# A change to a kernel

A Trainium2 kernel in raw Bass. Each change is traced through the code before it is run; then its result is given, and at the end why.

## The inputs

From the reference program:

~~~python
D_MODEL = 1024
BATCH = 1
SEQ = 256
DEPTH = 1
NORM_EPS = 1e-5
GLA_HEADS = 4
GLA_DK = 128
GLA_DV = 256
GLA_GATE_RANK = 16
GLA_TAU = 16.0
GLA_CHUNK = 64
SWA_Q_HEADS = 16
SWA_KV_HEADS = 2
SWA_GROUP = SWA_Q_HEADS // SWA_KV_HEADS
SWA_HEAD_DIM = 64
SWA_WINDOW = 128
ROPE_THETA = 10000.0
N_EXPERTS = 32
TOP_K = 4
D_FF = D_MODEL
SWIGLU_LIMIT = 7.0
SWIGLU_ALPHA = 1.702
MOE_BLOCK = 256
SPLIT_SIZES = (
    GLA_HEADS * GLA_DK,
    GLA_HEADS * GLA_DK,
    GLA_HEADS * GLA_DV,
    GLA_HEADS * GLA_DV,
    GLA_GATE_RANK,
    SWA_Q_HEADS * SWA_HEAD_DIM,
    SWA_KV_HEADS * SWA_HEAD_DIM,
    SWA_KV_HEADS * SWA_HEAD_DIM,
    D_MODEL,
    D_MODEL,
)
D_IN = sum(SPLIT_SIZES)
kernel_name = "hybrid_gla_swa_sink_moe"
_drawn_inputs = setup_inputs
def setup_inputs(seed: int = 0) -> dict:
    key = jax.random.key(seed)
    ks = jax.random.split(key, 20)
    f32 = jnp.float32
    L = DEPTH
    def nrm(k, shape, scale):
        return jax.random.normal(k, shape, f32) * scale
    return {
        "x": nrm(ks[0], (BATCH, SEQ, D_MODEL), 1.0),
        "g_mix": 1.0 + nrm(ks[1], (L, D_MODEL), 0.02),
        "w_in": nrm(ks[2], (L, D_MODEL, D_IN), D_MODEL ** -0.5),
        "b_in": nrm(ks[3], (L, D_IN), 0.02),
        "w_gla_gate": nrm(ks[4], (L, GLA_GATE_RANK, GLA_HEADS * GLA_DK), GLA_GATE_RANK ** -0.5),
        "b_gla_gate": nrm(ks[5], (L, GLA_HEADS * GLA_DK), 0.5),
        "g_gla_head": 1.0 + nrm(ks[6], (L, GLA_DV), 0.02),
        "w_gla_out": nrm(ks[7], (L, GLA_HEADS * GLA_DV, D_MODEL), (GLA_HEADS * GLA_DV) ** -0.5),
        "sinks": nrm(ks[8], (L, SWA_Q_HEADS), 1.0),
        "w_swa_out": nrm(ks[9], (L, SWA_Q_HEADS * SWA_HEAD_DIM, D_MODEL), (SWA_Q_HEADS * SWA_HEAD_DIM) ** -0.5),
        "w_out": nrm(ks[10], (L, D_MODEL, D_MODEL), D_MODEL ** -0.5),
        "g_ffn": 1.0 + nrm(ks[11], (L, D_MODEL), 0.02),
        "w_router": nrm(ks[12], (L, D_MODEL, N_EXPERTS), D_MODEL ** -0.5),
        "b_router": nrm(ks[13], (L, N_EXPERTS), 0.01),
        "w_e1": nrm(ks[14], (L, N_EXPERTS, D_MODEL, 2 * D_FF), D_MODEL ** -0.5),
        "b_e1": nrm(ks[15], (L, N_EXPERTS, 2 * D_FF), 0.01),
        "w_e2": nrm(ks[16], (L, N_EXPERTS, D_FF, D_MODEL), D_FF ** -0.5),
        "b_e2": nrm(ks[17], (L, N_EXPERTS, D_MODEL), 0.01),
        "g_final": 1.0 + nrm(ks[18], (D_MODEL,), 0.02),
    }
def setup_inputs(seed=0):
    import zlib
    import numpy as np
    out = dict(_drawn_inputs(seed))
    spreads = {}
    factors = {'g_gla_head': 3.36, 'sinks': 3.502, 'b_e1': 8.0, 'b_e2': 8.0, 'g_final': 2.907}
    for name, (base, spread) in spreads.items():
        noise = np.random.default_rng([zlib.crc32(name.encode()), seed]).standard_normal(out[name].shape)
        drawn = base * np.exp(spread * noise) if base else spread * noise
        out[name] = __import__('jax').numpy.asarray(drawn.astype(out[name].dtype))
    for name, factor in factors.items():
        out[name] = (out[name] * factor).astype(out[name].dtype)
    return out
~~~

## The kernel

This version passes the check below. Parts that the changes do not touch are left out, as marked.

~~~python
from contextlib import ExitStack
import numpy as np
import concourse.bass as bass
from concourse import mybir
ALU = mybir.AluOpType
ACT = mybir.ActivationFunctionType
F32 = mybir.dt.float32
F32R = mybir.dt.float32r
BF16 = mybir.dt.bfloat16
U32 = mybir.dt.uint32
I32 = mybir.dt.int32
AX_X = mybir.AxisListType.X
P = 128
D = 1024
SEQ = 256
TT = SEQ // P
KT = D // P
EPS = 1e-5
GH, GDK, GDV = 4, 128, 256
# ... lines 20 to 22 left out
RANK = 16
QH, HD = 16, 64
# ... lines 25 to 27 left out
HG = 4
NGRP = QH // HG * TT
NEG = -1e30
NE = 32
TOPK = 4
SLOTS = 64
PASSES = SEQ // SLOTS
# ... lines 35 to 37 left out
BW = 512
# ... lines 39 to 56 left out
KH = KT // 2
# ... lines 58 to 61 left out
NPJ = 3
C_GMIX, C_BQ, C_BK, C_BGA, C_BGB, C_BGATE, C_GFFN, C_BLR = 0, 8, 12, 16, 24, 32, 36, 44
NCV = 45
R_SINK, R_HEAD, R_ROUTER = 0, 16, 272
NROW = 304
# ... lines 67 to 96 left out
def program(nc, x, wblk, wskv, wgate, cv, rows, brow, tab, wrout, be1, be2, gfin, wexp, out):
    with ExitStack() as ctx:
# ... lines 99 to 103 left out
        with ExitStack() as rounded:
            slots_R = [rounded.enter_context(nc.sbuf_tensor(f"slot{n}_R", [P, SLOTW], F32R)) for n in range(NSLOT)]
            HT_R, GV_R, GR_R = [
                rounded.enter_context(nc.sbuf_tensor(name + "_R", shapes[name], F32R)) for name in ("HT", "GV", "GR")]
            rounded.enter_context(nc.sbuf_tensor("not_rounded", [P, 3 * D], F32R))
            SQ_R, SQR_R = [
                rounded.enter_context(nc.sbuf_tensor(name + "_R", shapes[name], F32R)) for name in ("SQ", "SQR")]
# ... lines 111 to 114 left out
        GRX = sb("GRX", [P, 5 * D])
        GR = GRX[:, 0:2 * D].rearrange("p (i d) -> p i d", i=TT)
        EXT1 = GRX[:, D:5 * D]
        X = GRX[:, 2 * D:4 * D].rearrange("p (i d) -> p i d", i=TT)
# ... lines 119 to 122 left out
        SIG = sb("SIG", [P, D])
# ... lines 124 to 128 left out
        ROW = sb("ROW", [P, NROW])
        TAB = sb("TAB", [P, NTAB])
        WR = sb("WR", [P, KT, NE])
# ... lines 132 to 142 left out
        WG = in_tail(GH * GDK)
# ... lines 144 to 168 left out
        S_CNT, S_CMP, S_NP = small(152, 1), small(153, PASSES), small(157, 1)
# ... lines 170 to 175 left out
        HTL, HTL_R = (slot(HTL_SLOT, r).rearrange("p (k t) -> p k t", k=KT) for r in (False, True))
        qT = feature(SQ)
        HT2 = (HT_R[:], HTL_R)
# ... lines 179 to 217 left out
        PS = ctx.enter_context(nc.psum_tensor("PS", [P, 8, 512], F32))
        def bk(b, w=512, p=P):
            return PS[0:p, b, 0:w]
        x_in, ident_in, tab_in, cv_in, row_in = sem("x_in"), sem("ident_in"), sem("tab_in"), sem("cv_in"), sem("row_in")
        wg_in, wr_in, be1_in, be2_in, gfin_in = sem("wg_in"), sem("wr_in"), sem("be1_in"), sem("be2_in"), sem("gfin_in")
        unit_in = [sem(f"unit_in{q}") for q in range(len(W_SLOTS))]
        hi_ready = sem("hi_ready")
        lo_v, lo_p = sem("lo_v"), sem("lo_p")
        first_used = sem("first_used")
        bias_in = [sem(f"bias_in{q}") for q in range(2)]
        pj_full = [sem(f"pj_full{b}") for b in range(NPJ)]
        pj_free = [sem(f"pj_free{b}") for b in range(NPJ)]
        ssq0, var0, sd0 = sem("ssq0"), sem("var0"), sem("sd0")
        diag_ready, rsr_full, xt_full, ht_raw, ht_hi, ht_ready = (
            sem("diag_ready"), sem("rsr_full"), sem("xt_full"), sem("ht_raw"), sem("ht_hi"), sem("ht_ready"))
# ... lines 233 to 239 left out
        gr_sig, gr_ready, gr_last = sem("gr_sig"), sem("gr_ready"), sem("gr_last")
# ... lines 241 to 247 left out
        rsp_in, rsp_ready, rsb_full, grs_ready = sem("rsp_in"), sem("rsp_ready"), sem("rsb_full"), sem("grs_ready")
# ... lines 249 to 255 left out
        resid_done, cnt_read = sem("resid_done"), sem("cnt_read")
# ... lines 257 to 271 left out
        def w_unit(u, rounded=False):
            return slot(W_SLOTS[w_slot(u)], rounded)[:, 0:unit_width(u)]
        def h_unit(u, rounded=False):
            return slot(H_SLOTS[(u - (NU - len(H_SLOTS))) % len(H_SLOTS)], rounded)[:, 0:unit_width(u)]
        def unit_width(u):
            return KH * (SKVW if BLOCKS[u // 2] == "skv" else BW)
        def by_pool(u):
            return u % 2 == 1 or u == 18
        def split_done(eng, u):
            n = sum(by_pool(m) == by_pool(u) for m in range(u + 1))
            eng.wait_ge(lo_p if by_pool(u) else lo_v, n + by_pool(u))
            if u == 0:
                eng.wait_ge(lo_p, 1)
# ... lines 285 to 292 left out
        def multiplied(eng, u):
            if u % 2 == 0:
                eng.wait_ge(first_used, u // 2 + 1)
            elif BLOCKS[u // 2] == "skv":
                eng.wait_ge(lr_full, 1)
            else:
                eng.wait_ge(pj_full[u % NPJ], u // NPJ + 1)
# ... lines 300 to 302 left out
        def _(sp):
            for i in range(TT):
                sp.dma_start(X[:, i, :], x[i * P:(i + 1) * P, :]).then_inc((x_in, x_in1)[i], 16)
            def bias(n):
                sp.dma_start(BRW[:, n % 2, :], brow[n:n + 1, :].partition_broadcast(P)).then_inc(bias_in[n % 2], 16)
            def first_chunk(c):
                s, dst = slot_of(c)
                if c == 0:
                    sp.wait_ge(gla_o, GH)
                    sp.wait_ge(sw_out, NGRP)
                if EARLY <= c < NCHUNK:
                    for n in (2 * s, 2 * s + 1):
                        if n in W_SLOTS:
                            multiplied(sp, NU - len(W_SLOTS) + W_SLOTS.index(n))
                        elif n in H_SLOTS:
# ... lines 318 to 320 left out
            for u in range(NU):
                if u >= len(W_SLOTS):
                    multiplied(sp, u - len(W_SLOTS))
                if BLOCKS[u // 2] == "skv":
                    sp.dma_start(w_unit(u), wskv[u % 2]).then_inc(unit_in[w_slot(u)], 16)
                else:
                    sp.dma_start(w_unit(u), wblk[u - 2 * (u >= 6)]).then_inc(unit_in[w_slot(u)], 16)
# ... lines 328 to 366 left out
            for i in range(TT):
                sp.wait_ge(out_ready, i + 1)
                sp.dma_start(out[i * P:(i + 1) * P, BW:D], OUTB[:, i, BW:D]).then_inc(out_done, 16)
# ... lines 370 to 373 left out
        @block.gpsimd
        def _(pool):
            nc.gpsimd.memset(PTG[:], 0.0).then_inc(gla_zero, 1)
            pool.wait_ge(hi_ready, 1)
# ... lines 378 to 386 stand in the diff
                pool.wait_ge(gr_sig, u - 13)
                nc.gpsimd.tensor_tensor(part, part, SIG[:, m * BW:(m + 1) * BW], ALU.mult).then_inc(gr_half, 1)
                pool.wait_ge(gr_half, u - 13)
                pv = part.rearrange("p (h d) -> p h d", h=2)
                nc.gpsimd.tensor_tensor(pv, pv, ROW[:, R_HEAD:R_HEAD + GDV].unsqueeze(1).broadcast_to([P, 2, GDV]),
                                        ALU.mult).then_inc(gr_ready, 1)
            for u in range(NU):
                if u == 21:
                    gr_finish(16)
                if by_pool(u):
                    pool.wait_ge(hi_ready, u + 1)
                    quarter = unit_width(u) // 4
                    for n in range(4):
                        part = slice(n * quarter, (n + 1) * quarter)
# ... lines 401 to 406 stand in the diff
                    nc.gpsimd.tensor_copy(TRIB[:, 0, :], TAB[:, T_TRI:T_TRI + P]).then_inc(tri_ready, 1)
                    nc.gpsimd.memset(TRIB[:, 1, :], 1.0).then_inc(tri_ready, 1)
                if u in (19, 20):
                    gr_finish(u - 5)
# ... lines 411 to 414 left out
            for q in range(2 * TT):
# ... lines 416 to 419 left out
                nc.gpsimd.tensor_tensor(left, x_part, hi, ALU.subtract).then_inc(rest1, 1)
                pool.wait_ge(xp2, q + 1)
                nc.gpsimd.tensor_tensor(lo, left, mid, ALU.subtract).then_inc(xp3, 1)
            pool.wait_ge(chunk_used, HELD)
            pool.dma_start(GF, gfin.partition_broadcast(P)).then_inc(gfin_in, 16)
        @block.tensor
        def _(pe):
            mm = nc.tensor.matmul
# ... lines 428 to 430 left out
            for a in range(4):
# ... lines 432 to 435 left out
                if a == 1:
                    pe.wait_ge(diag_ready, TT)
                    for i in range(TT):
                        last = mm(PS[:, 3, i * P:(i + 1) * P], TAB[:, T_ONE:T_ONE + P], DIAG[:, i * P:(i + 1) * P],
# ... lines 440 to 448 left out
            def dense(i, hooks={}):
                name = BLOCKS[i]
                token = name in TOKEN_MAJOR
                src = {"gl": OA2, "sw": OB2, "wo": MIX2}.get(name[:2], HT2)
                w = KVW if name == "skv" else BW
                width = SKVW if name == "skv" else BW
                banks = []
                for kh in range(2):
                    u = 2 * i + kh
                    split_done(pe, u)
                    ws = (h_unit(u, True), w_unit(u, True))
                    if name[:2] == "wo":
                        pe.wait_ge(mix_lo, 2 * (kh + 1))
                    def chain(dst, left, right):
                        for k in range(KH):
                            for a, b in ((0, 0), (1, 0), (0, 1)):
                                last = mm(dst, left(k, a), right(k, b), start=(kh == 0 and k == 0 and a + b == 0 and first),
                                          stop=(kh == 1 and k == KH - 1 and b == 1), skip_group_check=True)
                        return last
                    for half in range(2):
                        if kh == 0:
                            banks.append(pj_bank())
                        b = banks[half]
                        first = True
                        if token:
                            last = chain(bk(b, w), lambda k, p: src[p][:, KH * kh + k, half * P:(half + 1) * P],
                                         lambda k, p: ws[p][:, k * width:k * width + w])
                        else:
                            for f in range(2):
                                first = f == 0
                                c = (2 * half + f) * P
                                last = chain(PS[:, b, f * SEQ:(f + 1) * SEQ], lambda k, p: ws[p][:, k * width + c:k * width + c + P],
                                             lambda k, p: src[p][:, KH * kh + k, :])
                        if kh == 1:
                            last.then_inc(pj_full[b], 1)
                        elif half == 1 and name != "skv":
                            last.then_inc(first_used, 1)
                        if half == 1 and name == "skv":
                            first = True
                            last = chain(PS[:, 3, 0:SEQ], lambda k, p: ws[p][:, k * width + KVW:(k + 1) * width],
                                         lambda k, p: src[p][:, KH * kh + k, :])
                            last.then_inc(lr_full if kh else first_used, 1)
                        for step in hooks.get((kh, half), ()):
                            step()
            def transpose16(get_src, full):
                for a in range(4):
                    for q in range(4):
                        k, i = 2 * a + q // 2, q % 2
                        last = nc.tensor.transpose(PS[:, 4 + a, q * P:(q + 1) * P], get_src(i, k), ident)
# ... lines 498 to 522 stand in the diff
            def gate_input():
                pe.wait_ge(lr_ready, 1)
                pe.wait_ge(wg_in, 16)
                for h in range(GH):
                    last = mm(PS[:, 6 + h // 2, (h % 2) * SEQ:(h % 2 + 1) * SEQ], WG[0:RANK, h * GDK:(h + 1) * GDK],
                              LRT[0:RANK, :], start=True, stop=True)
# ... lines 529 to 540 left out
            def scores(n):
                i, g4 = n // (NGRP // TT), n % (NGRP // TT)
# ... lines 543 to 549 left out
                for hh in range(HG):
                    h = HG * g4 + hh
                    p0 = (h % 2) * HD
                    last = mm(PS[:, 4 + hh % 2, (hh // 2) * SEQ:(hh // 2) * SEQ + ns],
# ... lines 554 to 556 left out
            def probs_t(n):
                i = n // (NGRP // TT)
# ... lines 559 to 567 left out
            def values(n):
                i, g4 = n // (NGRP // TT), n % (NGRP // TT)
# ... lines 570 to 574 left out
                for hh in range(HG):
                    for st in range(i + 1):
                        last = mm(PS[:, 3, hh * HD:(hh + 1) * HD], PTS[:, n % 2, hh, st * P:(st + 1) * P],
                                  KVRAW[:, st, P + kv * HD:P + (kv + 1) * HD], start=(st == 0), stop=(st == i))
                last.then_inc(sw_o, 1)
            def swa_slot(n):
                def run(n=n):
                    if 0 <= n - 2 < NGRP:
                        values(n - 2)
                    if 0 <= n - 1 < NGRP:
                        probs_t(n - 1)
                    if n < NGRP:
# ... lines 587 to 593 left out
            def attention_t():
                pe.wait_ge(sw_out, NGRP)
# ... lines 596 to 638 left out
            def new_x_t(n):
                for i in range(TT):
                    evacuated(pe, 2 * (NB - 2 + n) + i)
                    for k in range(KH * n, KH * (n + 1)):
# ... lines 643 to 646 left out
            def logits(n):
                if n == 0:
                    pe.wait_ge(xnT_ready, 2)
                for k in range(KH * n, KH * (n + 1)):
                    if k % 2 == 0:
                        pe.wait_ge(xnT_ready, k // 2 + 1)
                    for i in range(TT):
                        last = mm(PS[:, 4 + i, 0:NE], xnT[:, k, i * P:(i + 1) * P], WR[:, k, :],
                                  start=(k == 0), stop=(k == KT - 1))
                return last
            pe.wait_ge(wr_in, 16)
            dense(NB - 1, {(0, 1): [lambda: new_x_t(0)], (1, 0): [lambda: logits(0)]})
            def residual(i, n):
                return mm(bk(2 * i + n), ident, X[:, i, n * BW:(n + 1) * BW], start=True, stop=True, skip_group_check=True)
# ... lines 661 to 669 left out
            mm(PS[:, 4, 0:NE], tri, MK[:, 0, :], start=True, stop=True)
            mm(PS[:, 4, NE:2 * NE], tri, MK[:, 1, :], start=True, stop=False)
            mm(PS[:, 4, NE:2 * NE], ones, MK[:, 0, :], start=False, stop=True)
            mm(PS[:, 4, 2 * NE:3 * NE], ones, MK[:, 0, :], start=True, stop=False)
            mm(PS[:, 4, 2 * NE:3 * NE], ones, MK[:, 1, :], start=False, stop=True).then_inc(rank_full, 1)
            def gather_scale():
                for n in range(3 * TT):
                    last = mm(PS[:, 5, SEQ:SEQ + SLOTS], RSP[:, n % TT, n // TT, :], SEL[:, n % TT, :],
                              start=(n == 0), stop=(n == 3 * TT - 1))
                last.then_inc(rsb_full, 1)
            def gather():
                for k in range(KT):
                    for n in range(3 * TT):
                        last = mm(PS[:, 7, k * SLOTS:(k + 1) * SLOTS], XP[n // TT][:, n % TT, k * P:(k + 1) * P],
                                  SEL[:, n % TT, :], start=(n == 0), stop=(n == 3 * TT - 1))
                last.then_inc(xg_full, 1)
            def scatter(i):
                for n in range(2):
                    rows = slice(n * SLOTS, (n + 1) * SLOTS)
                    last = mm(bk(2 * i + n), SELT[rows, i * P:(i + 1) * P], Y[rows, :],
                              start=False, stop=True, skip_group_check=True)
                return last
            def both_halves(b, lhsT, rhs, start, stop):
                for g in range(2):
                    last = mm(PS[g * SLOTS:(g + 1) * SLOTS, b, :], lhsT, rhs[:, g * 512:(g + 1) * 512],
# ... lines 695 to 698 left out
            gather_scale()
            pe.wait_ge(xp2, 2 * TT)
            pe.wait_ge(xp3, 2 * TT)
            gather()
# ... lines 703 to 708 stand in the diff
                def chunk(c):
                    n = j * CH + c
                    s, data = slot_of(n) if first and n < NCHUNK else refill(n)
                    if first and n < NCHUNK:
                        pe.wait_ge(slot_in[s], 16)
                    elif first and n < HELD:
# ... lines 715 to 722 left out
                for n in range(2):
                    both_halves(4 + n, SELE, BE1[:, n * D:(n + 1) * D], True, False)
                pe.wait_ge(xt_ready, e + 1)
                for c in range(CH1):
                    w = chunk(c)
                    for kk in range(2):
                        k = 2 * c + kk
                        for n in range(2):
                            last = both_halves(4 + n, XT[:, k, :], w[:, (2 * kk + n) * D:(2 * kk + n + 1) * D],
                                               False, k == KT - 1)
                    if c == 0:
                        pe.wait_ge(y_ready, e + 1)
                        for g in range(2):
                            last = mm(PS[g * SLOTS:(g + 1) * SLOTS, 6, :], SELE, BE2[:, g, :], start=True, stop=False)
# ... lines 737 to 752 left out
                for c in range(CH2):
                    w = chunk(CH1 + c)
                    for kk in range(4):
                        f = 4 * c + kk
                        o = (2 * (f % 4) + f // 4) * SLOTS
                        last = both_halves(6, AT[:, o:o + SLOTS], w[:, kk * D:(kk + 1) * D],
# ... lines 759 to 774 left out
        def _(act):
            fn = nc.scalar.activation
            steps = [0]
            def link(ins):
                steps[0] += 1
                ins.then_inc(act_step, 1)
                act.wait_ge(act_step, steps[0])
            def split(u):
# ... lines 783 to 785 left out
                fn(h_unit(u, True), w_unit(u), ACT.Copy).then_inc(hi_ready, 1)
# ... lines 787 to 800 left out
            for a in range(4):
                act.wait_ge(ht_raw, 2 * (a + 1))
                fn(HT_R[:, 2 * a:2 * a + 2, :], HTL[:, 2 * a:2 * a + 2, :], ACT.Copy).then_inc(ht_hi, 1)
# ... lines 804 to 809 left out
            fn(LRT[0:RANK, :], PS[0:RANK, 3, 0:SEQ], ACT.Identity, bias=col(C_BLR, p=RANK)).then_inc(lr_ready, 1)
            def feature_major(i, dst, c, func):
                for half in range(2):
                    u = 2 * i + half
                    act.wait_ge(pj_full[u % NPJ], u // NPJ + 1)
# ... lines 815 to 848 left out
            def gr_sigmoid(u):
# ... lines 850 to 853 left out
                fn(SIG[:, m * BW:(m + 1) * BW], GR[:, m, n * BW:(n + 1) * BW], ACT.Sigmoid).then_inc(gr_sig, 1)
# ... lines 855 to 886 left out
            act.wait_ge(gr_last, 1)
# ... lines 888 to 942 left out
            fn(RSP, S_RP[:, :, 0:3].unsqueeze(3).broadcast_to([P, TT, 3, P]), ACT.Copy).then_inc(rsp_ready, 1)
# ... lines 944 to 948 left out
            with act.Fori(0, passes) as b:
                with act.Fori(0, NE) as e:
# ... lines 951 to 954 left out
                    fn(AT, bk(4), ACT.Copy).then_inc(at_ready, 1)
                    act.wait_ge(selT_full, done + 1)
                    act.wait_ge(scattered, done + 1)
                    act.wait_ge(grs_ready, done + 2)
                    fn(SELT[0:SLOTS, :], PS[0:SLOTS, 5, 0:SEQ], ACT.Copy).then_inc(selT_a, 1)
                    act.wait_ge(chunk_used, done * CH + CH)
                    fn(Y, bk(6), ACT.Copy).then_inc(y_ready, 1)
            preload(ACT.Sqrt)
            def squares(i):
                act.wait_ge(moe_done, i + 1)
                for n in range(2):
                    fn(OUTB[:, i, n * BW:(n + 1) * BW], bk(2 * i + n), ACT.Square,
# ... lines 967 to 983 left out
        def _(dve):
            v = nc.vector
            steps = [0]
            def link(ins):
                steps[0] += 1
                ins.then_inc(dve_step, 1)
                dve.wait_ge(dve_step, steps[0])
# ... lines 991 to 993 left out
            def rest(u):
                dve.wait_ge(hi_ready, u + 1)
                v.tensor_tensor(w_unit(u, True), w_unit(u), h_unit(u, True).bitcast(F32), ALU.subtract).then_inc(lo_v, 1)
            mean_eps(S_SS, S_VAR, D, ssq0, TT, var0)
# ... lines 998 to 1004 left out
            link(v.tensor_copy(RSR, PS[:, 3, 0:SEQ]))
            for a in range(4):
                dve.wait_ge(xt_full, a + 1)
# ... lines 1008 to 1023 stand in the diff
                if part == 2:
                    v.tensor_copy(places[0], raw).then_inc(done, 1)
                else:
                    link(v.tensor_copy(places[0], raw))
                    link(v.tensor_copy(places[2 - part], places[0]))
                    link(v.tensor_tensor(raw, raw, places[0], ALU.subtract))
# ... lines 1030 to 1032 left out
            def biases2(part):
                dve.wait_ge(be2_in, 16)
                bias_part(part, BE2, BE2R, 1, be2_ready)
            def token_major(u, dst, w, done=None):
# ... lines 1037 to 1039 left out
                dve.wait_ge(pj_full[u % NPJ], u // NPJ + 1)
                v.tensor_tensor(dst, bk(u % NPJ, w), BRW[:, n % 2, 0:w], ALU.add).then_inc(pj_free[u % NPJ], 1)
            cos = TAB[:, T_COS:T_COS + TT * HALF].rearrange("p (i d) -> p i d", i=TT)
            sin = TAB[:, T_SIN:T_SIN + TT * HALF].rearrange("p (i d) -> p i d", i=TT)
            def rotate(src, dst, n, i, done):
                t1 = SIG[:, 0:n * HALF].rearrange("p (h d) -> p h d", h=n)
                t2 = SIG[:, BW:BW + n * HALF].rearrange("p (h d) -> p h d", h=n)
                c = cos[:, i, :].unsqueeze(1).broadcast_to([P, n, HALF])
                s = sin[:, i, :].unsqueeze(1).broadcast_to([P, n, HALF])
                v.tensor_tensor(t1, src[:, :, 0, :], c, ALU.mult)
                link(v.tensor_tensor(t2, src[:, :, 1, :], s, ALU.mult))
                for d in dst:
                    last = v.tensor_tensor(d[:, :, 0, :], t1, t2, ALU.subtract)
# ... lines 1053 to 1065 left out
            for u in range(6):
# ... lines 1067 to 1073 left out
                if 0 < u < 4:
                    rest(2 * u + 2)
            rotate_queries(1)
            def decay_sums():
                dve.wait_ge(gate_sp, 1)
                link(v.scalar_tensor_tensor(W2, TMP, 0.0, W1, ALU.min, ALU.subtract))
# ... lines 1080 to 1082 left out
            def block_exponents():
                bh = B.rearrange("p (h t) -> p h t", h=GH)
                v.tensor_tensor(W0.rearrange("p (h t) -> p h t", h=GH)[:, :, 0:P],
                                bh[:, :, P - 1:P].broadcast_to([P, GH, P]), bh[:, :, 0:P], ALU.subtract).then_inc(decay_in, 1)
                for w, half in ((W1, 64), (W2, 32)):
                    n = GH * SEQ // (2 * half)
                    wv = w.rearrange("p (n s t) -> p n s t", s=2, t=half)
                    bv = B.rearrange("p (n s t) -> p n s t", s=2, t=half)
                    ref = bv[:, :, 0, half - 1:half].broadcast_to([P, n, half])
                    v.tensor_tensor(wv[:, :, 0, :], ref, bv[:, :, 0, :], ALU.subtract)
                    v.tensor_tensor(wv[:, :, 1, :], bv[:, :, 1, :], ref, ALU.subtract).then_inc(decay_in, 1)
# ... lines 1094 to 1098 left out
            def decay_products(level):
# ... lines 1100 to 1106 left out
                elif level < 3:
                    w, half = ((W1, 64), (W2, 32))[level - 1]
                    dve.wait_ge(decay_out, level + 1)
                    a, q, k = (t.rearrange("p (n s t) -> p n s t", s=2, t=half) for t in (w, GQT, GKT))
# ... lines 1111 to 1124 left out
            rest(10)
            decay_sums()
            rest(12)
            dve.wait_ge(kt_full, 1)
            v.tensor_copy(KTT[:].rearrange("p g t -> p (g t)"), bk(3)).then_inc(kt_ready, 1)
# ... lines 1130 to 1133 left out
            def swa_mask(n):
                i, g4 = n // (NGRP // TT), n % (NGRP // TT)
                q, ns = n % 2, (i + 1) * P
                dve.wait_ge(sw_s, n + 1)
                m = (mask[:, P:SEQ] if i == 0 else mask).unsqueeze(1).broadcast_to([P, 2, ns])
# ... lines 1139 to 1144 left out
                link(v.tensor_reduce(S_MX[q], SS[:, q, :, 0:ns], AX_X, ALU.max))
                sink = ROW[:, R_SINK + HG * g4:R_SINK + HG * (g4 + 1)]
                link(v.tensor_tensor(S_MX[q], S_MX[q], sink, ALU.max))
                v.tensor_scalar(S_NM[q], S_MX[q], -1.0, None, ALU.mult)
                v.tensor_tensor(S_DS[q], sink, S_MX[q], ALU.subtract).then_inc(sw_max, 1)
            def swa_pt(n):
                i = n // (NGRP // TT)
# ... lines 1152 to 1154 left out
            def swa_out(n):
                i, g4 = n // (NGRP // TT), n % (NGRP // TT)
# ... lines 1157 to 1160 left out
                link(v.tensor_tensor(S_DEN[q], S_SUM[q], S_ES[q], ALU.add))
                link(v.reciprocal(S_RD[q], S_DEN[q]))
                dve.wait_ge(sw_o, n + 1)
                v.tensor_tensor(SQR[:, i, g4 * HG * HD:(g4 + 1) * HG * HD].rearrange("p (a b d) -> p b a d", a=2, b=2),
# ... lines 1165 to 1170 stand in the diff
                u = 10 + n
                evac = u % 2 == 1 and u < 18
                if evac:
                    dst, c = (GV, (u - 10) // 2 * BW) if u < 14 else (GR, (u - 14) // 2 * BW)
# ... lines 1175 to 1180 stand in the diff
                    swa_pt(n - 1)
                if n < NGRP:
                    swa_mask(n)
                if evac:
                    token_major(u, dst[:, 1, c:c + BW], BW)
                if not by_pool(n + 13):
                    rest(n + 13)
                if n == 0:
                    block_exponents()
                elif n == 1:
# ... lines 1191 to 1193 left out
            def rest_t(pair, full, done):
                dve.wait_ge(full, 4)
                for a in range(4):
                    hi = pair[0][:, 2 * a:2 * a + 2, :].bitcast(F32)
                    if done is obt_lo:
                        dve.wait_ge(obt_hi, a + 1)
                    else:
# ... lines 1201 to 1212 stand in the diff
            dve.wait_ge(gla_sc, 1)
            sc = PS[:, 4:8, :]
            v.tensor_copy(PTG[:, :, 0, :], sc[:, :, 0:P])
            tiles = sc[:, :, P:P + SEQ].rearrange("p h (i c) -> p h i c", i=TT)
# ... lines 1217 to 1220 left out
            for q in range(4):
                s = slice(32 * q, 32 * q + 32)
                last = v.tensor_tensor(PTG[s, :, 1:3, 32 * q:32 * q + 32], tiles[s, :, :, 96:128],
                                       TAB[s, T_DIAG:T_DIAG + 32].unsqueeze(1).unsqueeze(1).broadcast_to([32, GH, TT, 32]), ALU.mult)
            last.then_inc(gla_pt, 1)
            mean_eps(S_GS, S_GVAR, GDV, gla_sq, GH * TT, gla_var)
# ... lines 1227 to 1229 left out
            dve.wait_ge(gr_last, 1)
            for h in range(GH):
                for i in range(TT):
                    g = GR[:, i, h * GDV:(h + 1) * GDV]
                    n = TT * h + i
                    v.scalar_tensor_tensor(g, PS[:, 4 + h, i * GDV:(i + 1) * GDV], S_GRS[:, n:n + 1], g,
                                           ALU.mult, ALU.mult).then_inc(gla_oa, 1)
            rest(26)
            rest(28)
            rest_t(OA2, oat_full, oat_lo)
            biases1(0)
            rest(30)
            for i in (13, 14):
                for half in range(2):
                    u, c = 2 * i + half, 2 * (i - 13) + half
# ... lines 1245 to 1254 stand in the diff
                                MIX2[0][:, 2 * c:2 * c + 2, :].bitcast(F32).rearrange("p k t -> p (k t)"),
                                ALU.subtract).then_inc(mix_lo, 1)
            for i in (15, 16):
                for half in range(2):
                    u, c = 2 * i + half, 2 * (i - 15) + half
                    evacuated(dve, 2 * (11 + c // 2) + half)
                    dve.wait_ge(pj_full[u % NPJ], u // NPJ + 1)
                    v.tensor_tensor(GB[c], bk(u % NPJ), GB[c], ALU.mult).then_inc(pj_free[u % NPJ], 1)
                    evacuated(dve, u)
                    v.tensor_tensor(MIX[c], MIX[c], GB[c], ALU.add).then_inc(mix_ready, 1)
# ... lines 1265 to 1270 stand in the diff
                    rest(36)
            v.memset(SELT[0:SLOTS, :], 0.0).then_inc(selT_a, 1)
            v.memset(SELT[SLOTS:P, :], 0.0).then_inc(selT_b, 1)
            gffn = col(C_GFFN, KT)
            for i in (17, 18):
                for m in range(TT):
                    u = 2 * i + m
                    xs = X[:, m, (i - 17) * BW:(i - 16) * BW]
                    dve.wait_ge(pj_full[u % NPJ], u // NPJ + 1)
                    v.tensor_tensor(xs, bk(u % NPJ), xs, ALU.add).then_inc(pj_free[u % NPJ], 1)
                if i == 18:
                    dve.wait_ge(ssq1, 2 * TT)
                    link(v.tensor_reduce(S_SS, S_SQ.rearrange("p (i n) -> p i n", i=TT), AX_X, ALU.add))
                    v.tensor_scalar(S_VAR, S_SS, 1.0 / D, EPS, ALU.mult, ALU.add).then_inc(var1, 1)
                for a in range(2 * (i - 17), 2 * (i - 16)):
                    dve.wait_ge(xnT_full, a + 1)
                    v.tensor_tensor(xnT[:, 2 * a:2 * a + 2, :], PS[:, 4 + a, :].rearrange("p (k t) -> p k t", k=2),
                                    gffn[:, 2 * a:2 * a + 2].unsqueeze(2).broadcast_to([P, 2, SEQ]), ALU.mult).then_inc(xnT_ready, 1)
            dve.wait_ge(sd1, 1)
            link(v.reciprocal(S_RS, S_SD))
            rs, left = (a.unsqueeze(2) for a in (S_RS, S_RE))
            link(v.tensor_copy(S_RP[:, :, 0:1], rs))
            link(v.tensor_tensor(left, rs, S_RP[:, :, 0:1], ALU.subtract))
            link(v.tensor_copy(S_RP[:, :, 1:2], left))
            v.tensor_tensor(S_RP[:, :, 2:3], left, S_RP[:, :, 1:2], ALU.subtract).then_inc(rsp_in, 1)
            dve.wait_ge(lg_full, 1)
            for i in range(TT):
                last = v.scalar_tensor_tensor(LG[:, i, :], PS[:, 4 + i, 0:NE], S_RS[:, i:i + 1],
                                              ROW[:, R_ROUTER:R_ROUTER + NE], ALU.mult, ALU.add)
# ... lines 1300 to 1307 left out
            experts = TAB[:, T_IOTA:T_IOTA + NE].unsqueeze(1).broadcast_to([P, TOPK, NE])
            for i in range(TT):
                last = v.tensor_tensor(OH[:, i], experts, IDX[i][:, 0:TOPK].unsqueeze(2).broadcast_to([P, TOPK, NE]),
                                       ALU.is_equal)
            link(last)
            v.tensor_reduce(MK, OH.rearrange("p i k e -> p i e k"), AX_X, ALU.max).then_inc(mask_ready, 1)
# ... lines 1314 to 1320 left out
            scale_bank = PS[:, 5, SEQ:SEQ + SLOTS].unsqueeze(1).broadcast_to([P, KT, SLOTS])
            iota = TAB[:, T_IOTA:T_IOTA + SLOTS].unsqueeze(1).broadcast_to([P, TT, SLOTS])
            iota2 = TAB[:, T_IOTA:T_IOTA + SLOTS].unsqueeze(1).unsqueeze(1).broadcast_to([P, TT, 2, SLOTS])
            def spread(a):
                return a.broadcast_to([P, a.shape[1], SLOTS])
            def spread2(a):
                return a.unsqueeze(3).broadcast_to([P, TT, 2, SLOTS])
            def hot(a):
# ... lines 1329 to 1334 stand in the diff
            dve.wait_ge(xg_full, 1)
            v.tensor_tensor(XT, x_bank, GRS, ALU.mult).then_inc(xt_ready, 1)
            v.memset(RK[:, :, PASSES * NE:PASSES * NE + 1], 1e6)
# ... lines 1338 to 1344 stand in the diff
            v.tensor_copy(NBI[:], S_NP).then_inc(np_ready, 1)
            dve.wait_ge(eg_ready, TT)
            for i in range(TT):
                last = v.reciprocal(S_RG[i], S_ES4[i])
# ... lines 1349 to 1353 left out
            link(v.tensor_tensor(OG, OH, gates.unsqueeze(3).broadcast_to(top), ALU.mult))
            link(v.tensor_reduce(GT_, OG.rearrange("p i k e -> p i e k"), AX_X, ALU.add))
# ... lines 1356 to 1359 left out
            with dve.Fori(0, passes) as b:
                with dve.Fori(0, NE) as e:
# ... lines 1362 to 1370 left out
                    v.tensor_scalar(GLU, bk(4), LIMIT, None, ALU.min).then_inc(glu_ready, 1)
                    v.tensor_scalar(LIN, bk(5), -LIMIT, LIMIT, ALU.max, ALU.min).then_inc(u_read, 1)
# ... lines 1373 to 1380 left out
                    v.tensor_tensor(GRS, scale_bank, spread(gffn.unsqueeze(2)), ALU.mult).then_inc(grs_ready, 1)
                    dve.wait_ge(grs_ready, done + 2)
# ... lines 1383 to 1388 left out
            for i in range(TT):
                dve.wait_ge(moe_done, i + 1)
                for n in range(2):
                    dve.wait_ge(ssqf, 2 * i + max(n, i) + 1)
                    if n == 1 - i:
                        link(v.tensor_tensor(S_SS[:, i:i + 1], S_SQ[:, 2 * i:2 * i + 1], S_SQ[:, 2 * i + 1:2 * i + 2], ALU.add))
                        v.tensor_scalar(S_VAR[:, i:i + 1], S_SS[:, i:i + 1], 1.0 / D, EPS, ALU.mult, ALU.add).then_inc(varf, 1)
                    v.tensor_tensor(X[:, i, n * BW:(n + 1) * BW], bk(2 * i + n), GF[:, n * BW:(n + 1) * BW],
# ... lines 1397 to 1401 left out
                v.tensor_scalar(OUTB[:, i, BW:D], X[:, i, BW:D], S_RS[:, i:i + 1], None, ALU.mult).then_inc(out_ready, 1)
def kernel(**inputs):
# ... lines 1404 to 1406 left out
    x = f["x"].reshape(SEQ, D)
# ... lines 1408 to 1410 left out
    for name, size in (("gq", 512), ("gk", 512), ("gv", 1024), ("gr", 1024), ("lr", 16), ("sq", 1024),
# ... lines 1412 to 1441 left out
    rows = np.concatenate([sinks, f["g_gla_head"][0], f["b_router"][0]])[None, :]
# ... lines 1443 to 1467 left out
~~~

## The check

Each version is built for the chip and then run in the instruction-level simulator with its race detector on. The run must end, and the outputs must be finite and agree with the reference within bounds. A version can fail by a data race, a semaphore race, a deadlock, NaN or inf, wrong values, a read of memory that it has not written, or a refusal by the build. The simulator fills memory that was never written with NaN and refuses most reads of bytes that still belong to an earlier tile. The race detector takes semaphore waits and drains, with what follows from them, as order. Queue order serves between TensorE's matmuls and transposes, except in the row-tile case below; on another engine it does not order a compute instruction's write after an earlier compute instruction's read, whatever the distance. It also counts as data races, when nothing orders them, two engines on one PSUM bank and 32-partition quadrant, reads included; two matmuls from different row tiles of one tiling mode into one bank and quadrant; and two Pool instructions in which different Q7 cores both read or both write the same 16 partitions, the cores being counted from each operand's start partition. A wait on an engine's compute instruction covers its earlier compute instructions. Most reads of SBUF or PSUM bytes last written under another tensor's name are refused, padding included.

## Change 1, to the kernel above

~~~diff
--- before.py
+++ after.py
@@ -378,9 +378,6 @@
             half = unit_width(0) // 2
             nc.gpsimd.tensor_tensor(w_unit(0, True)[:, half:2 * half], w_unit(0)[:, half:2 * half],
                                     h_unit(0, True)[:, half:2 * half].bitcast(F32), ALU.subtract).then_inc(lo_p, 1)
-            pool.dma_start(ROW[:], rows.partition_broadcast(P)).then_inc(row_in, 16)
-            pool.dma_start(WG[0:RANK, :], wgate).then_inc(wg_in, 16)
-            pool.dma_start(WR[:], wrout).then_inc(wr_in, 16)
             def gr_finish(u):
                 n, m = (u - 14) // 2, u % 2
                 part = GR[:, m, n * BW:(n + 1) * BW]
@@ -401,6 +398,10 @@
                         last = nc.gpsimd.tensor_tensor(w_unit(u, True)[:, part], w_unit(u)[:, part],
                                                        h_unit(u, True)[:, part].bitcast(F32), ALU.subtract)
                     last.then_inc(lo_p, 1)
+                if u == 5:
+                    pool.dma_start(WG[0:RANK, :], wgate).then_inc(wg_in, 16)
+                    pool.dma_start(ROW[:], rows.partition_broadcast(P)).then_inc(row_in, 16)
+                    pool.dma_start(WR[:], wrout).then_inc(wr_in, 16)
                 if u == 17:
                     pool.wait_ge(row_in, 16)
                     pool.wait_ge(tab_in, 16)
@@ -498,25 +499,24 @@
                     last.then_inc(full, 1)
             def first_block():
                 banks = [pj_bank(), pj_bank()]
-                terms = (((0, 0), (1, 0), (0, 1)), ((0, 0), (0, 1), (1, 0)))
-                for u in range(2):
-                    for term, (a, b) in enumerate(terms[u]):
-                        if a + b == 0:
-                            pe.wait_ge(hi_ready, u + 1)
-                        elif b:
-                            split_done(pe, u)
-                        w = (h_unit(u, True), w_unit(u, True))[b]
-                        for k in range(KH):
-                            if k % 2 == 0 and a + b == 0:
-                                pe.wait_ge(ht_hi, 2 * u + k // 2 + 1)
-                            elif k % 2 == 0 and a:
-                                pe.wait_ge(ht_ready, 2 * u + k // 2 + 1)
-                            for half in range(2):
-                                last = mm(bk(banks[half]), HT2[a][:, KH * u + k, half * P:(half + 1) * P],
-                                          w[:, k * BW:(k + 1) * BW], start=(u + term + k == 0),
-                                          stop=(u == 1 and term == 2 and k == KH - 1), skip_group_check=True)
-                                if term == 2 and k == KH - 1 and (u or half):
-                                    last.then_inc(pj_full[banks[half]] if u else first_used, 1)
+                terms = ((0, 0, 0), (0, 1, 0), (1, 0, 0), (0, 0, 1), (1, 1, 0), (1, 0, 1))
+                for u, a, b in terms:
+                    if a + b == 0:
+                        pe.wait_ge(hi_ready, u + 1)
+                    elif b:
+                        split_done(pe, u)
+                    w = (h_unit(u, True), w_unit(u, True))[b]
+                    for k in range(KH):
+                        if k % 2 == 0 and a + b == 0:
+                            pe.wait_ge(ht_hi, 2 * u + k // 2 + 1)
+                        elif k % 2 == 0 and a:
+                            pe.wait_ge(ht_ready, 2 * u + k // 2 + 1)
+                        for half in range(2):
+                            last = mm(bk(banks[half]), HT2[a][:, KH * u + k, half * P:(half + 1) * P],
+                                      w[:, k * BW:(k + 1) * BW], start=(u + a + b + k == 0),
+                                      stop=(u == 1 and b == 1 and k == KH - 1), skip_group_check=True)
+                            if b == 1 and k == KH - 1 and (u or half):
+                                last.then_inc(pj_full[banks[half]] if u else first_used, 1)
             first_block()
             dense(1)
             dense(2)
@@ -703,6 +703,7 @@
             pe.wait_ge(be1_ready, 1)
             pe.wait_ge(be2_ready, 1)
             pe.wait_ge(cnt_read, 1)
+            pe.wait_ge(grs_ready, 1)
             def expert(turn, j):
                 e = turn * UNROLL + j
                 first = isinstance(turn, int)
@@ -1008,16 +1009,16 @@
                 for k in range(2 * a, 2 * a + 2):
                     v.scalar_tensor_tensor(HTL[:, k, :], PS[:, 4 + a, (k % 2) * SEQ:(k % 2 + 1) * SEQ],
                                            col(C_GMIX + k), RSR, ALU.mult, ALU.mult).then_inc(ht_raw, 1)
-                if a == 1 or a == 3:
+                if a == 3:
+                    half = unit_width(0) // 2
+                    dve.wait_ge(hi_ready, 1)
+                    v.tensor_tensor(w_unit(0, True)[:, 0:half], w_unit(0)[:, 0:half],
+                                    h_unit(0, True)[:, 0:half].bitcast(F32), ALU.subtract).then_inc(lo_v, 1)
+                if a % 2 == 1:
                     for n in range(a - 1, a + 1):
                         dve.wait_ge(ht_hi, n + 1)
                         v.tensor_tensor(HT2[1][:, 2 * n:2 * n + 2, :], HTL[:, 2 * n:2 * n + 2, :],
                                         HT_R[:, 2 * n:2 * n + 2, :].bitcast(F32), ALU.subtract).then_inc(ht_ready, 1)
-                if a == 1:
-                    half = unit_width(0) // 2
-                    dve.wait_ge(hi_ready, 1)
-                    v.tensor_tensor(w_unit(0, True)[:, 0:half], w_unit(0)[:, 0:half],
-                                    h_unit(0, True)[:, 0:half].bitcast(F32), ALU.subtract).then_inc(lo_v, 1)
             rest(2)
             def bias_part(part, dst, raw, base, done):
                 places = [dst[(base + n) % 3 * NE:((base + n) % 3 + 1) * NE] for n in range(3)]
@@ -1165,6 +1166,13 @@
                                 PS[:, 3, 0:HG * HD].rearrange("p (b a d) -> p b a d", a=2, b=2),
                                 S_RD[q].rearrange("p (b a) -> p b a", a=2).unsqueeze(3).broadcast_to([P, 2, 2, HD]),
                                 ALU.mult).then_inc(sw_out, 1)
+            def gr_finish():
+                dve.wait_ge(gr_sig, 4)
+                g = GR[:, 1, BW:D]
+                link(v.tensor_tensor(g, g, SIG[:, BW:D], ALU.mult))
+                gv = g.rearrange("p (h d) -> p h d", h=2)
+                v.tensor_tensor(gv, gv, ROW[:, R_HEAD:R_HEAD + GDV].unsqueeze(1).broadcast_to([P, 2, GDV]),
+                                ALU.mult).then_inc(gr_last, 1)
             dve.wait_ge(row_in, 16)
             DECAY_SLOTS = [2, 3, 5, 7]
             for n in range(NGRP + 2):
@@ -1175,6 +1183,8 @@
                     token_major(u - 1, dst[:, 0, c:c + BW], BW)
                 if n == NGRP:
                     swa_pt(n - 1)
+                if n == NGRP + 1:
+                    gr_finish()
                 if n - 2 >= 0:
                     swa_out(n - 2)
                 if 0 <= n - 1 < NGRP - 1:
@@ -1201,12 +1211,6 @@
                         dve.wait_ge(oat_hi, a + 1)
                     v.tensor_tensor(pair[1][:, 2 * a:2 * a + 2, :], PS[:, 4 + a, :].rearrange("p (k t) -> p k t", k=2), hi,
                                     ALU.subtract).then_inc(done, 1)
-            dve.wait_ge(gr_sig, 4)
-            g = GR[:, 1, BW:D]
-            link(v.tensor_tensor(g, g, SIG[:, BW:D], ALU.mult))
-            gv = g.rearrange("p (h d) -> p h d", h=2)
-            v.tensor_tensor(gv, gv, ROW[:, R_HEAD:R_HEAD + GDV].unsqueeze(1).broadcast_to([P, 2, GDV]),
-                            ALU.mult).then_inc(gr_last, 1)
             rest_t(OB2, obt_full, obt_lo)
             rest(24)
             dve.wait_ge(gla_zero, 1)
@@ -1245,10 +1249,12 @@
                     evacuated(dve, 2 * (9 + c // 2) + half)
                     dve.wait_ge(pj_full[u % NPJ], u // NPJ + 1)
                     v.tensor_tensor(MIX[c], bk(u % NPJ), MIX[c], ALU.mult).then_inc(pj_free[u % NPJ], 1)
-                biases2(i - 13)
                 if i == 13:
+                    biases2(0)
+                    rest(32)
+                else:
                     biases1(1)
-                rest(2 * i + 6)
+                    biases2(1)
             def mix_rest(c):
                 dve.wait_ge(mix_hi, c + 1)
                 v.tensor_tensor(MIX2[1][:, 2 * c:2 * c + 2, :].rearrange("p k t -> p (k t)"), MIX[c],
@@ -1265,6 +1271,7 @@
                 for half in range(2):
                     mix_rest(2 * (i - 15) + half)
                 if i == 15:
+                    rest(34)
                     biases1(2)
                     biases2(2)
                     v.memset(Y, 0.0).then_inc(y_ready, 1)
@@ -1329,6 +1336,7 @@
                 return TAB[0:3 * NE, a].broadcast_to([3 * NE, SLOTS])
             v.tensor_tensor(SEL, iota, spread(RK[:, :, 0:1]), ALU.is_equal).then_inc(sel_ready, 1)
             v.tensor_copy(SELE, hot(slice(T_HOT, T_HOT + 1))).then_inc(sele_ready, 1)
+            v.tensor_reduce(S_CNT, PS[:, 4, 2 * NE:3 * NE], AX_X, ALU.max).then_inc(cnt_read, 1)
             dve.wait_ge(rsb_full, 1)
             v.tensor_tensor(GRS, scale_bank, spread(gffn.unsqueeze(2)), ALU.mult).then_inc(grs_ready, 1)
             dve.wait_ge(grs_ready, 1)
@@ -1338,7 +1346,6 @@
             for b in range(1, PASSES):
                 last = v.tensor_scalar(RK[:, :, b * NE:(b + 1) * NE], RK[:, :, 0:NE], float(-b * SLOTS), None, ALU.add)
             link(last)
-            v.tensor_reduce(S_CNT, PS[:, 4, 2 * NE:3 * NE], AX_X, ALU.max).then_inc(cnt_read, 1)
             dve.wait_ge(cnt_read, 1)
             link(v.tensor_scalar(S_CMP, TAB[:, T_THR:T_THR + PASSES], S_CNT, None, ALU.is_lt))
             link(v.tensor_reduce(S_NP, S_CMP, AX_X, ALU.add))
~~~

### Trace

1. The hunks in order.
 - Pool: the DMAs of `ROW`, `WG`, `WR` (`row_in`, `wg_in`, `wr_in`) move from before the unit loop to after unit 5.
 - `first_block`: six terms (u, a, b) in a new order; banks 0 and 1, `first_used`, `pj_full`.
 - PE: new `grs_ready` wait before the experts.
 - DVE: the lower half of unit 0's remainder (`lo_v`) moves from a == 1 to a == 3.
 - DVE: `gr_finish` (`gr_sig`, `GR`, `SIG`, `gr_last`) moves from after the SWA loop into n == 9.
 - DVE: `biases1(1)` and `rest(34)` move later.
 - DVE: the `S_CNT` reduction of bank 4 (`cnt_read`) moves ahead of the `rsb_full` wait.

2. DMAs: can a reader come before them, or a cycle form? `WG` is read in `gate_input` after `pe.wait_ge(wg_in, 16)`. `ROW` is read by Pool after its wait at u == 17, and by DVE in `swa_mask`, `gr_finish` and the router logits after `dve.wait_ge(row_in, 16)`. `WR` is read after `pe.wait_ge(wr_in, 16)`. All three semaphores still count to 16 once, with one DMA each, the full count that the Trainium skill's DMA page requires. Pool issues them after `last.then_inc(lo_p, 1)` of unit 5, so Pool's share of PE's skv block (unit 5's remainder) is issued before the DMAs. Pool needs only `hi_ready` 6 to get there. Nothing printed makes unit 5's split depend on `wg_in` or `row_in`. The body of `in_tail` is left out, so where `WG` lies is unseen. The later write still follows every Pool wait that the old one followed, so nothing is lost against any earlier occupant, and later occupants still have to follow `gate_input`'s read, as before.

3. `first_block`, values. Old products: for u = 0 and 1, (0,0), (1,0), (0,1). New list: u=0 has (0,0), (1,0), (0,1); u=1 has (0,0), (1,0), (0,1). All six remain, none twice. `start=(u + a + b + k == 0)` is true only for term one, k = 0, once for each of the two banks. Each start clears the whole bank's bits and the rest accumulate, as the skill's PSUM page describes. Stop falls on the last term, k = 3.

4. `first_block`, waits by hand.
 - (0,0,0): `hi_ready` 1, `ht_hi` 1 at k=0 and 2 at k=2.
 - (0,1,0): `ht_ready` 1, 2; weights `h_unit(0)`.
 - (1,0,0): `hi_ready` 2, `ht_hi` 3, 4.
 - (0,0,1): `split_done(0)` waits `lo_v` 1 and `lo_p` 1; both halves are ready.
 - (1,1,0): `ht_ready` 3, 4.
 - (1,0,1): `split_done(1)` has n = 1, by_pool true, so `lo_p` 2: Pool's half of unit 0 gives 1, unit 1 gives 2.
 Every operand is covered.

5. Releases. Is unit 0 freed too early? `first_used` fires at b == 1, k == 3, u = 0, half = 1, in the fourth term. The terms after it read only unit 1. `pj_full[0]` and `pj_full[1]` fire once each in the last term, and `multiplied(1)` waits on `pj_full[1]` ≥ 1, the very last matmul. TensorE matmuls complete in program order, per the skill's TensorE page. Each semaphore count equals the old one.

6. Does the order close a cycle? `first_used` 1 now comes after `ht_hi` 4 and `hi_ready` 2. A cycle would need ACT to wait for unit 0's release before its fourth `HT_R` copy. The printed ACT loop waits only `ht_raw, 2 * (a + 1)`; the few lines after each copy are left out, and so are those inside `split`. SP waits `multiplied` only from u = `len(W_SLOTS)`. No printed line makes the cycle; the left-out ones remain a small doubt.

7. Unit 0's lower half on DVE. At a == 3 DVE has already raised `ht_raw` to 8, so ACT can reach `ht_hi` 4. `dve.wait_ge(hi_ready, 1)` precedes the subtraction, which keeps its operands. Between a = 1 and a = 3 DVE touches `HTL`, banks 5 to 7 and `HT2[1]`, none needing `hi_ready`. `lo_v` is raised for unit 0 before `rest(2)`, so the counts 1, 2 and so on still name the same units. Closed.

8. `gr_finish` at n == NGRP + 1 = 9, with NGRP = 8. Its region `GR[:, 1, BW:D]` is unit 17's. The loop evacuates it at n = 7 (u = 17, c = 512). `gr_sig` 4 follows ACT's sigmoid of unit 17, which reads that data, so both the read of `SIG` and the overwrite of `GR` are ordered. The first product is linked before the second. The `ROW` wait precedes the loop. Pool's units 14, 15 and 16 touch other `GR` regions, and its own waits `gr_sig, u - 13` reach only 3.

9. Could DVE hang at n = 9? Now `swa_out(7)` and `rest(22)` follow the wait for `gr_sig` 4. ACT would have to place unit 17's sigmoid behind something needing `sw_out` 8 or unit 22's remainder. The sigmoid needs GR data from n = 7 and, for `SIG`'s upper half, Pool's work on unit 15 (at u == 20), which needs `hi_ready` 20 at most. ACT's order around lines 855 to 886 is left out, so the deciding placement is unseen. Printed dependencies give no path from `sw_out` 8 to `gr_sig` 4.

10. Coverage lost from `gr_last`: it formerly also covered `swa_out(7)` and `rest(22)`. DVE's own later wait on it needs only the GR product. `attention_t` uses `sw_out, NGRP`, and `split_done` uses `lo_v`, so their PE readers keep separate orders. ACT's lines after `act.wait_ge(gr_last, 1)` are left out; the sigmoid scratch `SIG` is still covered, since its last DVE read precedes `gr_last`.

11. Biases. New order: `biases2(0)`, `rest(32)`; then `biases1(1)`, `biases2(1)`; then two `mix_rest`, `rest(34)`, `biases1(2)`, `biases2(2)`. Parts 0, 1, 2 stay in order within each bias, with their links. `lo_v` goes 30, 32, 34, 36 as before. PE needs unit 34 first in block 17, while DVE at i = 15 consumes blocks 15 and its `mix_rest` needs only `mix_hi` 1 and 2, made from `mix_ready`. No cycle appears.

12. `S_CNT` moved. Bank 4 columns 64 to 95 come from the last rank matmuls; `SEL` uses `RK`, made from the ranks before this point (those lines are left out, as is the `rank_full` wait, which must precede `RK`'s reading of the same bank). The reduction is [128, 32] to [128, 1] on VectorE, with one PSUM input. PE meanwhile writes bank 5 in `gather_scale` and bank 7 in `gather`, not bank 4. `S_CMP` still follows `dve.wait_ge(cnt_read, 1)`.

13. What did the late `cnt_read` cover for PE? It covered the `GRS` read of bank 5 and the `XT` read of bank 7. The experts first write banks 4 and 5 by `both_halves(4 + n, SELE, BE1...)`. Bank 4 is covered by `cnt_read`, whose instruction also follows `SELE`'s copy. Bank 5 is covered by the added `pe.wait_ge(grs_ready, 1)`, raised by exactly the instruction that reads `scale_bank`. Bank 7 waits for `xt_ready, e + 1`, raised by the `XT` product. `RK`'s later passes are also no longer covered, but no printed PE operand is `RK`.

14. Is the new wait satisfiable? `gather_scale` raises `rsb_full` before PE reaches it, and DVE then raises `grs_ready` to 1. Later increments come from DVE itself and only add, so no other increment can meet the wait early.

15. Weighing: the riskiest new access is PE's first bias matmul into bank 5 beside DVE's `GRS` read, closed by `pe.wait_ge(grs_ready, 1)`. The residual risk is a hang through ACT's unprinted order around `gr_sigmoid(17)`. The expectation is a pass.

Verdict before the run: it passes the check (chance of passing: 86 in 100).

### Result

The version passed the check. It also gave the right result on a Trainium2 chip.

## Why change 1 passed

A near version failed with a data race:

~~~text
PsumBankConflict: PSUM bank conflict (core 0): PE WRITE(PS) and the earlier DVE READ(PS) both use PSUM bank 5, partitions 0-31, and nothing orders them: the earlier instruction is DVE instruction #273 and engine PE is only synchronized with DVE instructions through #272.
Prior Instruction I-4918 : DVE TensorTensor wait:S[rsb_full]>=1 out=[dt.float32@KTT_set:[[512, 128], [1, 512]]] in=[dt.float32@PS_set+2816:[[4096, 128], [0, 8], [1, 64]], dt.float32@CV_set+36:[[45, 128], [1, 8], [0, 64]]] op=AluOpType.mult  update:S[grs_ready]++1
[cut]
~~~

From that version to this one:

~~~diff
--- before.py
+++ after.py
@@ -704,4 +704,5 @@
             pe.wait_ge(be2_ready, 1)
             pe.wait_ge(cnt_read, 1)
+            pe.wait_ge(grs_ready, 1)
             def expert(turn, j):
                 e = turn * UNROLL + j
~~~

The place most easily broken is PSUM bank 5. DVE reads it in `v.tensor_tensor(GRS, scale_bank, ...)`, and PE's first expert bias matmuls, `both_halves(4 + n, SELE, BE1...)` with n = 1, write it again.

Before the change, the `S_CNT` reduction stood after the `GRS` and `XT` products. PE's wait on `cnt_read` therefore covered the bank 5 read as well. The change moves that reduction ahead of `dve.wait_ge(rsb_full, 1)`, so `cnt_read` no longer says anything about the `GRS` read.

The added `pe.wait_ge(grs_ready, 1)` restores the order, because `grs_ready` is raised by the very instruction that reads the bank.

The near version lacks only this line. Its message names a DVE multiply reading `PS_set+2816`, which is 5 × 512 + 256, and updating `grs_ready`: the `GRS` product, #273. PE was ordered only through #272, likely the moved `S_CNT` reduction. The PE writer is named only as a write; it is likely the first bias matmul into bank 5.

The deciding rule, that two engines on one bank and quadrant must be ordered, stands in the check, in the message and in the Trainium skill's PSUM page. That page also says that the chip does not arbitrate such a collision.

The trace in hindsight. The forecast was right. Step 13 decided it: it listed what the late `cnt_read` had covered and closed bank 5 with the added wait, which the near version's message confirms. 

Steps 6 and 9 left ACT's order open, and the pass settles that these versions do not hang there. Step 2 could not see where `WG` lies, and step 12 assumed an unprinted `rank_full` wait; the checker found no fault at either. Step 10 rested on unprinted ACT lines after `gr_last`.

To carry over. When an instruction that raises a semaphore is moved ahead of others on its engine, list every earlier read and write, in SBUF as in PSUM, that its wait used to cover, and check that the next conflicting access on another engine (for a PSUM bank and quadrant, any access) is still ordered after it by waits or drains, or what follows from them.
